# A change to a kernel

A Trainium2 kernel in Tile for eight cores. Each change is traced through the code before it is run; then its result is given, and at the end why.

## The inputs

From the reference program:

~~~python
D_MODEL = 1024
BATCH = 1
SEQ = 512
DEPTH = 1
MLA_HEADS = 8
MLA_NOPE = 64
MLA_ROPE = 32
MLA_V = 64
MLA_QK = MLA_NOPE + MLA_ROPE
MLA_Q_RANK = 384
MLA_KV_RANK = 256
ROPE_THETA = 10000.0
NSA_HEADS = 8
NSA_KV_HEADS = 2
NSA_GROUP = NSA_HEADS // NSA_KV_HEADS
NSA_HEAD_DIM = 64
N_BRANCH = 3
CMP_BLOCK = 32
CMP_STRIDE = 16
CMP_HIDDEN = 128
SEL_BLOCK = 64
SEL_TOP_N = 16
WINDOW = 512
FORCE_SCORE = 1e4
REL_BUCKETS = 32
REL_MAX_DIST = 128
D_FF = 4 * D_MODEL
Q_BLOCK = 128
SEL_Q_BLOCK = 64
EPS = 1e-6
MLA_OUT = MLA_HEADS * MLA_V
NSA_OUT = NSA_HEADS * NSA_HEAD_DIM
MIX_WIDTH = MLA_OUT + NSA_OUT
IN_SPLIT_SIZES = (MLA_Q_RANK, MLA_KV_RANK, MLA_ROPE, NSA_HEADS * NSA_HEAD_DIM,
                  2 * N_BRANCH * NSA_KV_HEADS * NSA_HEAD_DIM, N_BRANCH * NSA_HEADS)
D_IN = sum(IN_SPLIT_SIZES)
kernel_name = "hymba_mla_nsa_hybrid_block"
_drawn_inputs = setup_float32
def setup_float32(seed: int = 0) -> dict:
    key = jax.random.key(0)
    ks = jax.random.split(key, 21)
    L = DEPTH
    def nrm(k, shape, scale):
        return jax.random.normal(k, shape, jnp.float32) * scale
    def gain(k, shape):
        return 1.0 + 0.01 * jax.random.normal(k, shape, jnp.float32)
    return {
        "x": nrm(ks[0], (BATCH, SEQ, D_MODEL), 1.0),
        "ln1_g": gain(ks[1], (L, D_MODEL)),
        "w_in": nrm(ks[2], (L, D_MODEL, D_IN), D_MODEL ** -0.5),
        "mla_cq_norm_g": gain(ks[3], (L, MLA_Q_RANK)),
        "mla_ckv_norm_g": gain(ks[4], (L, MLA_KV_RANK)),
        "mla_w_uq": nrm(ks[5], (L, MLA_Q_RANK, MLA_HEADS * MLA_QK), MLA_Q_RANK ** -0.5),
        "mla_w_ukv": nrm(ks[6], (L, MLA_KV_RANK, MLA_HEADS * (MLA_NOPE + MLA_V)), MLA_KV_RANK ** -0.5),
        "mla_q_gain": gain(ks[7], (L, MLA_QK)),
        "mla_k_gain": gain(ks[8], (L, MLA_QK)),
        "nsa_q_gain": gain(ks[9], (L, NSA_HEAD_DIM)),
        "nsa_k_gain": gain(ks[10], (L, N_BRANCH, NSA_HEAD_DIM)),
        "nsa_cmp_pe": nrm(ks[11], (L, 2, CMP_BLOCK, NSA_HEAD_DIM), 0.1),
        "nsa_cmp_w1": nrm(ks[12], (L, 2, CMP_BLOCK * NSA_HEAD_DIM, CMP_HIDDEN), (CMP_BLOCK * NSA_HEAD_DIM) ** -0.5),
        "nsa_cmp_w2": nrm(ks[13], (L, 2, CMP_HIDDEN, NSA_HEAD_DIM), CMP_HIDDEN ** -0.5),
        "rel_bias": nrm(ks[14], (REL_BUCKETS, NSA_HEADS), 0.5),
        "grp_norm_mla": gain(ks[15], (L, MLA_OUT)),
        "grp_norm_nsa": gain(ks[16], (L, NSA_OUT)),
        "w_o": nrm(ks[17], (L, MIX_WIDTH, D_MODEL), MIX_WIDTH ** -0.5),
        "ln2_g": gain(ks[18], (L, D_MODEL)),
        "w_up": nrm(ks[19], (L, D_MODEL, D_FF), D_MODEL ** -0.5),
        "w_down": nrm(ks[20], (L, D_FF, D_MODEL), D_FF ** -0.5),
    }
def setup_float32(seed=0):
    import zlib
    import numpy as np
    out = dict(_drawn_inputs(seed))
    spreads = {}
    factors = {'ln1_g': 4.749,
     'mla_cq_norm_g': 8.0,
     'mla_ckv_norm_g': 7.623,
     'mla_q_gain': 8.0,
     'mla_k_gain': 8.0,
     'nsa_q_gain': 8.0,
     'nsa_k_gain': 8.0,
     'grp_norm_mla': 8.0,
     'grp_norm_nsa': 8.0,
     'ln2_g': 7.643}
    for name, (base, spread) in spreads.items():
        noise = np.random.default_rng([zlib.crc32(name.encode()), seed]).standard_normal(out[name].shape)
        drawn = base * np.exp(spread * noise) if base else spread * noise
        out[name] = __import__('jax').numpy.asarray(drawn.astype(out[name].dtype))
    for name, factor in factors.items():
        out[name] = (out[name] * factor).astype(out[name].dtype)
    return out
def setup_inputs():
    return {k: jnp.asarray(v).astype(jnp.bfloat16) for k, v in setup_float32(0).items()}
~~~

## The kernel

This version passes the check below. Parts that the changes do not touch are left out, as marked.

~~~python
import math
import ml_dtypes
import numpy as np
import concourse.bass as bass
from concourse import mybir
BF = mybir.dt.bfloat16
F16 = mybir.dt.float16
F32 = mybir.dt.float32
ACT = mybir.ActivationFunctionType
OP = mybir.AluOpType
AX = mybir.AxisListType
EPS = 1e-6
GROUPS = [list(range(8))]
RANKS = ("core_a", "core_b", "hbm")
L = 1024
# ... lines 16 to 62 left out
class Plan:
    HOP = {"P": 0.22, "V": 0.15, "S": 0.15, "G": 0.2, "D": 0.1}
    def __init__(self, nc):
        self.ops, self.tiles, self.decls = [], {}, {}
        self.wr, self.rd, self.users = {}, {}, {}
# ... lines 68 to 70 left out
    def op(self, engs, cost, fn, r, w, at=0.0, lag=0.0):
        if not isinstance(cost, tuple):
            cost = (cost,)
        i = len(self.ops)
        deps = set()
        r, w = r.split(), w.split()
        for n in r:
            assert n in self.wr, n
            deps.add(self.wr[n])
        for n in w:
            if n in self.wr:
                deps.add(self.wr[n])
            deps.update(self.rd.get(n, ()))
        slots = [n for n in dict.fromkeys(r + w) if n[0] in "@#"]
        for n in slots:
            self.users.setdefault(n, []).append(i)
        new = [n for n in w if n[0] in "@#" and n not in self.wr]
        for n in w:
            self.wr[n], self.rd[n] = i, []
        for n in r:
            self.rd.setdefault(n, []).append(i)
        deps.discard(i)
        self.ops.append(dict(e=engs, c=dict(zip(engs, cost)), f=fn, d=deps, s=slots, new=new, at=at, lag=lag))
    def run(self, caps, fill):
        ops = self.ops
        N = len(ops)
        succ = [[] for _ in ops]
        for i, o in enumerate(ops):
            for d in o["d"]:
                succ[d].append(i)
        tail = [0.0] * N
        for i in range(N - 1, -1, -1):
            o = ops[i]
            tail[i] = min(o["c"].values()) + o["lag"] + max([tail[j] + 0.15 for j in succ[i]], default=0.0)
        free = dict.fromkeys("PVSGD", 0.0)
        end, eng = [None] * N, [None] * N
        ring = {p: [] for p in caps}
# ... lines 108 to 113 stand in the diff
                o = ops[i]
# ... lines 115 to 120 stand in the diff
                    if k >= 0:
                        us = self.users[ring[p][k]]
# ... lines 123 to 131 stand in the diff
                    for d in o["d"]:
                        hop = (0.07 if e == "V" else 0.0) if eng[d] == e else self.HOP[eng[d]]
                        t = max(t, end[d] + ops[d]["lag"] + hop)
                    if e != "P":
                        for n in o["s"]:
                            if n[0] == "@" and n in busy and busy[n][1] != e:
                                t = max(t, busy[n][0] + 0.12)
                    best.append((t + o["c"][e], t, e))
                _, t, e = min(best)
                cand.setdefault(e, []).append((t, i))
            assert cand, [ops[i]["s"] for i in left]
            pick = None
            for e, l in cand.items():
                t = min(l)[0]
                t, i = max((x for x in l if x[0] <= t + 0.05), key=lambda x: tail[x[1]])
                if pick is None or t < pick[0]:
# ... lines 148 to 154 stand in the diff
                ring[n.split(".")[0]].append(n)
            if e != "P":
                for n in o["s"]:
                    busy[n] = (end[i], e)
            left.discard(i)
            order.append((i, e, t, gap))
        for i, e, t, gap in order:
            o = ops[i]
# ... lines 163 to 168 stand in the diff
def kernel(tc, ins, outs):
    nc = tc.nc
    V, S, G, P, D = nc.vector, nc.scalar, nc.gpsimd, nc.tensor, nc.sync
    S.preload_act_table_set("natural_log_exp_and_others")
    ET = mybir.EngineType
    with tc.sbuf_pool(name="sb", bufs=1) as sb, tc.sbuf_pool(name="rot", bufs=2) as rot, tc.psum_pool(
        name="ps", bufs=4
    ) as ps, tc.psum_pool(name="pd", bufs=2) as pd, tc.manual_schedule(
        engines={ET.PE, ET.Activation, ET.DVE, ET.Pool, ET.SP}
    ):
        _body(nc, tc, ins, outs[0], V, S, G, P, D, sb, rot, ps, pd)
def _body(nc, tc, ins, out, V, S, G, P, D, sb, rot, ps, pd):
    c_bf, c_oh, c_rope = _consts()
    d_bf, d_oh, d_rope = nc.inline_tensor(c_bf, "cbf"), nc.inline_tensor(c_oh, "coh"), nc.inline_tensor(c_rope, "crope")
    bias_dram = nc.dram_tensor("bias_scratch", [128, L], BF)
    def t_(shape, dt, name, tag=None):
        return sb.tile(shape, dt, name=name, tag=tag or name)
    def bank(shape, dt=F32):
        return ps.tile(shape, dt, name="bank", tag="bank")
    def duo(shape, dt=F32):
        return pd.tile(shape, dt, name="duo", tag="duo")
    def rr(shape, dt, tag, bufs=2):
        return rot.tile(shape, dt, name=tag, tag=tag, bufs=bufs)
    SD, GD, DD = S.dma_start, G.dma_start, D.dma_start
# ... lines 193 to 195 left out
    oh = t_([33, L], BF, "oh")
# ... lines 197 to 201 left out
    w2 = t_([128, 2, 64], BF, "w2")
    x = t_([128, 4, 1024], BF, "x", "a")
    xv = ins["x"][0].rearrange("(t p) d -> p t d", p=128)
    w_in = ins["w_in"][0].rearrange("(k p) c -> p k c", p=128)
    wl = t_([128, 8, 84], F16, "wl")
    wl_r = wl[:].bitcast(BF)
    wn = t_([128, 8, 472], F16, "wn")
    wn_r = wn[:].bitcast(BF)
# ... lines 210 to 214 left out
        DD(out=x[:, t], in_=xv[:, t])
    spid = D.partition_id()
    DD(out=wl_r, in_=w_in[:, :, bass.ds(spid * 84, 84)])
    g64 = (spid // 4) * 64
    def load_kv(col, br, s):
        DD(out=wn_r[:, :, col : col + 64], in_=w_in[:, :, bass.ds(g64 + (1184 + br * 256 + s * 128), 64)])
    DD(out=wn_r[:, :, 0:64], in_=w_in[:, :, bass.ds(spid * 64 + 672, 64)])
# ... lines 222 to 228 left out
    DD(out=oh[:], in_=d_oh[:])
    DD(out=rb[0:32], in_=ins["rel_bias"][:, :])
    DD(out=wkv_r[48:84, 0, 0:128], in_=ukv[0:36])
    DD(out=wkv_r[:, 1:3, 0:128], in_=ukv[36:204].rearrange("(s p) c -> p s c", p=84))
    DD(out=wkv_r[0:52, 3, 0:128], in_=ukv[204:256])
    DD(out=wkv_r[52:84, 3, 128:192], in_=d_bf[0:32, 272:336])
    DD(out=wq_r[:, 0:4], in_=uq[0:336].rearrange("(s p) c -> p s c", p=84))
    DD(out=wq_r[0:48, 4], in_=uq[336:384])
# ... lines 237 to 257 left out
    idb = idt[:]
    tri = cb[:, 0:128]
    latm = cb[:84, 128:144].rearrange("p (s c) -> p s c", c=2)
    wz = t_([128, 512], BF, "wz")
# ... lines 262 to 266 left out
    epst = t_([128, 1], F32, "epst")
# ... lines 268 to 287 left out
    def rstd(dst, src, scale):
        n = src.shape[0]
        S.activation(dst, src, ACT.Ln, bias=epst[:n, :], scale=scale)
        S.activation(dst, dst, ACT.Exp, scale=-0.5)
    def fill(dst, n):
        for i in range(n):
            P.matmul(dst, wz[:, 0:128], wz[:, 0 : dst.shape[-1]], start=True, stop=True, skip_group_check=True)
    pl = Plan(nc)
    T = pl.tiles
    op = pl.op
    def B(name, shape, dt=F32):
        pl.decl("@b." + name, lambda: bank(shape, dt), dt == F32)
    def DU(name, shape, dt=F32):
        pl.decl("@d." + name, lambda: duo(shape, dt), dt == F32)
    def RR(name, pool, shape, dt):
        pl.decl("#" + pool + "." + name, lambda: rr(shape, dt, pool, 2), False)
    def pe(n, cols):
        return n * (max(cols, 64) / 2400 + 0.004) + 0.02
    def cp(e, o, i):
        S.copy(o, i) if e == "S" else (V if e == "V" else G).tensor_copy(o, i)
    def sc(e, o, i, f):
        if e == "S":
            S.activation(o, i, ACT.Copy, scale=f)
        else:
            (V if e == "V" else G).tensor_scalar(o, i, f, None, op0=OP.mult)
    def sqr(e, o, i):
        if e == "S":
            S.activation(o, i, ACT.Square)
        else:
# ... lines 317 to 322 stand in the diff
    P.transpose(p[:], gv1[:], idb[:8, :8])
    V.tensor_copy(gt1[:], p[:])
    xT = t_([128, 8, 512], BF, "xT", "b")
    ss1 = t_([128, 4], F32, "ss1")
    s1 = t_([128, 4], F32, "s1")
    junk = t_([128, 1024], BF, "junk")
    s1bc = t_([128, 512], F32, "s1bc")
# ... lines 330 to 332 left out
    tk = lambda t: slice(128 * t, 128 * t + 128)
    def x_tr(t):
        for u in range(2):
            n = "x%d%d" % (t, u)
            B(n, [128, 4, 128], BF)
            def f(e, u=u, n=n):
                for k in range(4):
                    P.transpose(T["@b." + n][:, k], x[:, t, 128 * (4 * u + k) : 128 * (4 * u + k) + 128], idb)
            op("P", pe(4, 128), f, "", "@b." + n, at=13.3 + 0.45 * t)
            op(
                "VS",
                (0.34, 0.48),
                lambda e, u=u, n=n: cp(e, xT[:, 4 * u : 4 * u + 4, tk(t)], T["@b." + n][:]),
# ... lines 346 to 348 left out
    def gram(t):
        B("g%d" % t, [128, 128])
        def f(e):
            for k in range(8):
                xk = xT[:, k, tk(t)]
                P.matmul(T["@b.g%d" % t][:], xk, xk, start=k == 0, stop=k == 7)
        op("P", pe(8, 128), f, "xT%d0 xT%d1" % (t, t), "@b.g%d" % t)
        op(
            "V",
            0.25,
            lambda e: V.tensor_tensor_reduce(dgf[:, t], T["@b.g%d" % t][:], idf[:], 1.0, 0.0, OP.mult, OP.add, ss1[:, t : t + 1]),
            "@b.g%d" % t,
            "dg%d ss%d" % (t, t),
        )
    for t in range(4):
# ... lines 364 to 373 stand in the diff
    for h in range(2):
        DU("l%d" % h, [84, 2, 128])
        for u in range(2):
            t = 2 * h + u
            def f(e=None, t=t, u=u, h=h):
                for k in range(8):
                    P.matmul(T["@d.l%d" % h][:, u], wl[:, k], xT[:, k, tk(t)], start=k == 0, stop=k == 7)
            op("P", pe(8, 128), f, XT(t) + wl8, "@d.l%d" % h)
        B("sb%d" % h, [128, 2, 128])
        hs = slice(256 * h, 256 * h + 256)
        def f(e=None, h=h):
            for u in range(2):
                P.matmul(T["@b.sb%d" % h][:, u], onesf[:], dgf[:, 2 * h + u], start=True, stop=True)
        op("P", pe(8, 128), f, "dg%d dg%d" % (2 * h, 2 * h + 1), "@b.sb%d" % h)
        op(
            "S",
            0.75,
            lambda e, h=h, hs=hs: rstd(s1bc[:, hs], T["@b.sb%d" % h][:].rearrange("p u q -> p (u q)"), 1.0 / 1024),
            "@b.sb%d" % h,
            "bc%d" % h,
        )
        op(
            "V",
            0.35,
            lambda e, h=h, hs=hs: tt(e, lat_s[:, hs], T["@d.l%d" % h][:].rearrange("p u q -> p (u q)"), s1bc[:84, hs], OP.mult),
            "bc%d @d.l%d" % (h, h),
            "ls%d" % h,
        )
    op("S", 0.35, lambda e: rstd(s1[:], ss1[:], 1.0 / 1024), "ss0 ss1 ss2 ss3", "s1")
    rbb = t_([33, 128], BF, "rbb")
    bfull = t_([128, L], BF, "bfull")
    op("V", 0.14, lambda e: V.tensor_copy(rbb[:], rb[:].to_broadcast([33, 128])), "", "rbb", at=17.5)
# ... lines 406 to 415 left out
    bt = t_([128, 256], BF, "bt")
    bc = t_([31, 512], BF, "bc")
# ... lines 418 to 421 left out
    op("G", 0.35, lambda e: G.tensor_scalar(gsc[:, 0], gb[:, 0], 96**-0.5, None, op0=OP.mult), "", "gs0", at=17.7)
    op("G", 0.2, lambda e: G.tensor_copy(gsc[:, 1], gb[:, 1]), "", "gs1", at=17.7)
    for i in range(2):
        o = 128 * i
        for c, a, b, ra, ga in ((0.35, 0, 64, None, 0), (0.41, 64, 96, 0, 64), (0.28, 96, 112, 32, 80), (0.28, 112, 128, 48, 64)):
            def f(e, i=i, o=o, a=a, b=b, ra=ra, ga=ga):
                dst = tab[:, :, o + a : o + b]
                src = b4(gsc[:, i, ga : ga + b - a], b - a)
                if ra is None:
                    G.tensor_copy(dst, src)
                else:
                    G.tensor_tensor(out=dst, in0=rope[:, :, ra : ra + b - a], in1=src, op=OP.mult)
            op("G", c, f, "gs%d" % i, "tb%d%d" % (i, a))
    TB = " ".join("tb%d%d" % (i, a) for i in range(2) for a in (0, 64, 96, 112))
    st = {}
    def lat_go(e):
        st["c1"] = tc.collective(replica_groups=GROUPS, shared_outs=[lat[:]], sems=1)
        st["c"] = st["c1"].__enter__()
        st["c"].remote_dma_broadcast_einops(lat[:], lat_s[:], remote_sem=st["c"].sems[0], repeat="R p f -> S p R f")
        G.memset(w1[0:1, 0, 0:1], 0.0)
    def lat_wait(e):
        st["c"].wait_inc(st["c"].sems[0], 16, acquire=[lat[:]])
        st["c1"].__exit__(None, None, None)
    w1 = t_([128, 8, 128], BF, "w1")
    op("G", 0.3, lat_go, "ls0 ls1", "LAT gate1", lag=2.3)
# ... lines 447 to 472 stand in the diff
    gto = t_([128, 1], F32, "gto")
    peT = t_([128, 8], F16, "peT")
    B("gv", [128, 40], BF)
    B("gvo", [128, 1], BF)
    B("pe", [128, 8], BF)
    op("P", 0.06, lambda e: P.transpose(T["@b.gv"][:], gv[:], idb[:40, :40]), "", "@b.gv", at=18.6)
    op("VS", (0.12, 0.25), lambda e: cp(e, gt[:], T["@b.gv"][:]), "@b.gv", "gt")
    op("P", 0.06, lambda e: P.transpose(T["@b.gvo"][:], gvo[:], idb[:1, :1]), "", "@b.gvo", at=24)
    op("VS", (0.07, 0.2), lambda e: cp(e, gto[:], T["@b.gvo"][:]), "@b.gvo", "gto")
    op("P", 0.06, lambda e: P.transpose(T["@b.pe"][:], pe_r[:].rearrange("j s d -> j (s d)"), idb[:8, :8]), "", "@b.pe", at=20)
    op("VS", (0.07, 0.2), lambda e: cp(e, peT[:], T["@b.pe"][:]), "@b.pe", "peT")
    op("V", 0.08, lambda e: V.tensor_tensor(out=s1q[:], in0=s1[:], in1=s1[:], op=OP.mult), "s1", "s1q")
    op("V", 0.07, lambda e: V.tensor_scalar(qs[:], gt[:, 24:25], 0.125, None, op0=OP.mult), "gt", "qs")
# ... lines 486 to 488 left out
    gain(wn, "wq", 0, 192, 17.6, (0.18, 0.35), "VS")
    wq8 = " ".join("wq%d" % k for k in range(8))
    for h in range(2):
        pq = "@b.q%d" % h
        B("q%d" % h, [128, 2, 192])
        hs = slice(2 * h, 2 * h + 2)
        for u in range(2):
            def f(e, t=2 * h + u, u=u, pq=pq):
                for k in range(8):
                    P.matmul(T[pq][:, u], xT[:, k, tk(t)], wn[:, k, 0:192], start=k == 0, stop=k == 7)
# ... lines 499 to 508 left out
        V.tensor_tensor(out=nf[:], in0=nf[:], in1=f[:].unsqueeze(2).to_broadcast([128, 4, 3]), op=OP.mult)
# ... lines 510 to 513 left out
        def f(e, t=t):
            V.tensor_tensor(
                out=nh[:, t, 64:256].rearrange("p (c d) -> p c d", c=3),
                in0=T["@b.q%d" % (t // 2)][:, t % 2].rearrange("p (c d) -> p c d", c=3),
                in1=nf[:, t].unsqueeze(2).to_broadcast([128, 3, 64]),
                op=OP.mult,
            )
# ... lines 521 to 529 left out
    for j, (i, o) in enumerate(((0, 0), (64, 128), (128, 64))):
        op(
# ... lines 532 to 536 left out
            at=20,
# ... lines 538 to 551 left out
            def f(e, t=2 * h + u, u=u, pm=pm):
                for s in range(5):
                    P.matmul(T[pm][:, u, 0:128], lat[:, s, tk(t)], wq[:, s], start=s == 0, stop=s == 4)
                for s in range(4):
                    P.matmul(T[pm][:, u, 128:320], lat[:, 4 + s, tk(t)], wkv[:, s], start=s == 0, stop=s == 3)
            op("P", pe(5, 128) + pe(4, 192), f, "lat " + MW, pm)
        for u in range(2):
            def f(e, t=2 * h + u, u=u, pm=pm):
                for s in range(8):
                    P.matmul(T[pm][:, u, 320:322], lsq[:, s, tk(t)], latm[:, s], start=s == 0, stop=s == 7)
# ... lines 562 to 584 left out
    def f(e):
        for t in range(4):
            P.transpose(T["@b.nq"][:, tk(t)], nh[:, t, 0:128], idh[:])
    op("P", pe(4, 128), f, "nhd nh0 nh1 nh2 nh3", "@b.nq")
    def f(e):
        for t in range(4):
            P.transpose(T["@b.nk"][:, tk(t)], nh[:, t, 128:256], idh[:])
# ... lines 592 to 617 left out
    for i, (n, rd) in enumerate((("mq", "qh"), ("mk", "kh kr"))):
        B(n, [96, 512], F16)
        def f(e, i=i, n=n):
            for t in range(4):
                P.transpose(T["@b." + n][:, tk(t)], qkh[:, t, 96 * i : 96 * i + 96], idh[:])
        op("P", pe(4, 128), f, rd, "@b." + n)
        op("VS", (0.34, 0.48), lambda e, i=i, n=n: cp(e, mT[:, i], T["@b." + n][:]), "@b." + n, "mT%d" % i)
    kcT = t_([128, 544], F16, "kcT_raw")
    tx = t_([128, 31, 8], F16, "tx")
    hall = t_([128, 8, 64], F16, "hall")
    gain(wn, "wc", 344, 472, 23, (0.17, 0.3, 0.45))
    wc8 = " ".join("wc%d" % k for k in range(8))
    B("kc", [128, 512])
    def f(e):
        for k in range(8):
            P.matmul(T["@b.kc"][:], wn[:, k, 344:472], xT[:, k], start=k == 0, stop=k == 7)
    op("P", pe(8, 512), f, "".join(XT(t) for t in range(4)) + wc8, "@b.kc")
    op("V", 0.61, lambda e: tt(e, kcT[:, 0:512], T["@b.kc"][:], s1bc[:], OP.mult), "@b.kc bc0 bc1", "kcT")
    def f(e):
        G.tensor_tensor(
            out=tx[:],
            in0=kcT[:, bass.ds((gpid % 4) * 8, 496)].rearrange("p (c j) -> p c j", j=16)[:, :, 0:8],
            in1=peT[:].unsqueeze(1).to_broadcast([128, 31, 8]),
            op=OP.add,
        )
    op("G", 0.9, f, "kcT peT", "tx")
    for s in range(2):
        B("h%d" % s, [128, 31])
    def f(e):
        for j in range(8):
            for s in range(2):
# ... lines 649 to 655 stand in the diff
    wd = t_([128, 16, 1024], BF, "wd")
    wuv = ins["w_up"][0].rearrange("(k p) c -> p k c", p=128)
    wdv = ins["w_down"][0].rearrange("(k p) c -> p k c", p=128)
    def hall_go(e):
        st["h1"] = tc.collective(replica_groups=GROUPS, shared_outs=[hall[:]], sems=1)
        st["h"] = st["h1"].__enter__()
        st["h"].remote_dma_broadcast_einops(hall[:], hp[:], remote_sem=st["h"].sems[0], repeat="R p f -> S p R f")
        G.memset(wu[0:1, 0, 0:1], 0.0)
    def hall_wait(e):
        st["h"].wait_inc(st["h"].sems[0], 16, acquire=[hall[:]])
        st["h1"].__exit__(None, None, None)
    def wu_load(e):
        for h in range(2):
            for i in range(4):
                DD(
                    out=wu[:, 2 * i : 2 * i + 2, 1024 * h : 1024 * h + 1024],
# ... lines 672 to 681 stand in the diff
        B("v%d" % h, [128, 2, 152])
        for u in range(2):
# ... lines 684 to 690 stand in the diff
                "SV",
                (0.26, 0.2),
                lambda e, t=t, u=u, pv=pv: sc(e, vsw[:, :, t, 0:64], T[pv][:, u, 0:128].rearrange("p (a d) -> p a d", a=2), s1[:, t : t + 1]),
                pv + " s1",
                "vs%d" % t,
            )
            op("SV", (0.17, 0.1), lambda e, t=t, u=u, pv=pv: sc(e, gl[:, t], T[pv][:, u, 128:152], s1[:, t : t + 1]), pv + " s1", "gl%d" % t)
    op("S", 0.18, lambda e: S.activation(gl[:], gl[:], ACT.Exp, scale=-1.0), "gl0 gl1 gl2 gl3", "gle")
    def f(e):
        G.tensor_copy(
            gate[:].rearrange("p t b -> p (t b)"),
            gl[:].rearrange("p t (b h) -> p (t b) h", h=8)[:, :, bass.ds(gpid, 1)].rearrange("p a b -> p (a b)"),
        )
    op("G", 0.3, f, "gle", "gate")
    op("V", 0.08, lambda e: V.tensor_scalar(gi[:], gate[:], 1e30, 1.0, op0=OP.min, op1=OP.add), "gate", "gi")
    hs4 = t_([128, 62], F32, "hs4")
    se = t_([128, 62], F32, "silu")
    hid = t_([128, 62], F16, "hid")
# ... lines 709 to 711 left out
    op(
        "V",
        0.35,
        lambda e: V.reduce_sum(hs4[:], hall[:, bass.ds((vpid // 4) * 4, 4), 0:62].rearrange("p r c -> p c r"), axis=AX.X),
        "hall",
        "hs4",
    )
    op("S", 0.15, lambda e: S.activation(se[:], hs4[:], ACT.Exp, scale=-1.0), "hs4", "se0")
    op("V", 0.1, lambda e: V.tensor_scalar(se[:], se[:], 1e30, 1.0, op0=OP.min, op1=OP.add), "se0", "se1")
    op("V", 0.47, lambda e: V.reciprocal(se[:], se[:]), "se1", "se2")
    op("VG", (0.14, 0.25), lambda e: tt(e, hid[:], hs4[:], se[:], OP.mult), "se2 hs4", "hid")
    B("ck", [31, 2, 64])
# ... lines 724 to 730 stand in the diff
    op("S", 0.55, f, "@b.ck", "kss")
    op("VS", (0.14, 0.25), lambda e: cp(e, vc[:, 0:64], T["@b.ck"][:, 1]), "@b.ck", "vc")
    op("VS", (0.2, 0.25), lambda e: sc(e, kch[:], T["@b.ck"][:, 0], kss[:]), "@b.ck kss", "kch")
    B("ckt", [64, 32], F16)
    op("P", 0.06, lambda e: P.transpose(T["@b.ckt"][:, 0:31], kch[:], idh[:31, :31]), "kch", "@b.ckt")
    op("VS", (0.15, 0.25), lambda e: sc(e, kc[0:64], T["@b.ckt"][:, 0:31], gt[0:64, 26:27]), "@b.ckt gt", "kc")
    ocat = t_([128, 4, 128], F16, "ocat")
    oacc = t_([128, 4, 64], F32, "oacc")
    snd = t_([128, 8, 66], F32, "snd")
    rcv = t_([128, 8, 66], F32, "rcv")
    snd_h, rcv_h = snd[:].bitcast(F16), rcv[:].bitcast(F16)
    def scores(p, t, q, kT, bias):
        n = t + 1
        tok = slice(128 * t, 128 * t + 128)
        kw = dict(skip_group_check=True)
        if bias:
            P.matmul(p[:, tok], bt[:, 0:128], idb, start=True, stop=False, **kw)
            if t >= 1:
                P.matmul(p[:, 128 * (t - 1) : 128 * t], bt[:, 128:256], idb, start=False, stop=False, **kw)
            if t >= 2:
                P.matmul(p[:, 0 : 128 * (t - 1)], idb, bfar[:, 0 : 128 * (t - 1)], start=False, stop=False, **kw)
        else:
            P.matmul(p[:, tok], idb, tri, start=True, stop=False, **kw)
        P.matmul(p[:, 0 : 128 * n], q, kT[:, 0 : 128 * n], start=False, stop=True, **kw)
    def nsa(t):
        n = t + 1
        I = "n%d" % t
# ... lines 758 to 763 left out
        ps_, e_, pt_, pT, po = "@d." + I, "#e2." + I, "#pt2." + I, "@b." + I + "t", "@b." + I + "o"
        def f(e):
            for i, q in enumerate((nqlo, nqhi)):
                scores(T[ps_][:, i], t, q[:, tk(t)], nkT, True)
# ... lines 768 to 775 left out
        def f(e):
            for i in range(2):
                S.activation(
                    T[e_][:, i, 0 : 128 * n],
                    T[ps_][:, i, 0 : 128 * n],
                    ACT.Exp,
                    bias=m[:, i : i + 1],
                    accum_out=z[:, i : i + 1],
                )
        op("S", 2 * (0.24 + 0.107 * n), f, ps_ + " m" + I, e_ + " z" + I)
        def f(e):
            for i in range(2):
                for j in range(n):
                    P.transpose(T[pT][:, i, j], T[e_][:, i, 128 * j : 128 * j + 128], idh[:])
        op("P", pe(2 * n, 128), f, e_, pT + " " + pt_)
        op("VS", (0.07 + 0.133 * n, 0.12 + 0.213 * n), lambda e: cp(e, T[pt_][:, :, 0:n], T[pT][:, :, 0:n]), pT, pt_)
        def f(e):
            V.scalar_tensor_tensor(c[:], z[:], 1e-30, gi[:, t, 1:3], op0=OP.max, op1=OP.mult)
            V.reciprocal(c[:], c[:])
        op("V", 0.3, f, "z" + I + " gi", "c" + I)
        def f(e):
            for i in range(2):
                for j in range(n):
                    P.matmul(T[po][:, i], T[pt_][:, i, j], vsw[:, i, j, 0:64], start=j == 0, stop=j == n - 1)
# ... lines 800 to 808 left out
    def mla(t):
        n = t + 1
        I = "m%d" % t
# ... lines 812 to 817 left out
        ps_, e_, pt_, pT, po = "@b.s" + I, "#e1." + I, "#pt1." + I, "@d." + I + "t", "@b." + I + "o"
# ... lines 819 to 833 left out
        def f(e):
            for j in range(n):
                P.transpose(T[pT][:, j], T[e_][:, 128 * j : 128 * j + 128], idh[:])
        op("P", pe(n, 128), f, e_, pT + " " + pt_)
        op("VS", (0.07 + 0.067 * n, 0.1 + 0.107 * n), lambda e: cp(e, T[pt_][:, 0:n], T[pT][:, 0:n]), pT, pt_)
        def f(e):
            V.tensor_scalar(c[:], z[:], 1e-30, None, op0=OP.max)
            V.reciprocal(c[:], c[:])
        op("V", 0.3, f, "z" + I, "c" + I)
        def f(e):
            for j in range(n):
                P.matmul(T[po][:], T[pt_][:, j], vm[:, j, 0:64], start=j == 0, stop=j == n - 1)
# ... lines 846 to 859 left out
    def f(e):
        for t in range(4):
            P.matmul(T["@b.cs"][:, t, 0:31], nqlo[:, tk(t)], kc[:], start=True, stop=False)
            P.matmul(T["@b.cs"][:, t, 0:31], bc[:, tk(t)], idb[:31, :31], start=False, stop=True)
    op("P", pe(8, 64), f, "kc nql BT", "@b.cs")
    op("V", 0.2, lambda e: V.tensor_reduce(mc[:], T["@b.cs"][:, :, 0:31], axis=AX.X, op=OP.max), "@b.cs", "mc0")
    op("V", 0.1, lambda e: V.tensor_scalar(mc[:], mc[:], -1e29, None, op0=OP.max), "mc0", "mc")
    op("V", 0.2, lambda e: tt(e, scs[:], T["@b.cs"][:, :, 0:31], mc[:].unsqueeze(2).to_broadcast([128, 4, 31]), OP.subtract), "@b.cs mc", "scs")
    op("S", 0.2, lambda e: S.activation(ec[:], scs[:], ACT.Exp), "scs", "ec")
    def f(e):
        for t in range(4):
            P.transpose(T["@b.ct"][:, t], ec[:, t], idh[:])
    op("P", pe(4, 128), f, "ec", "@b.ct")
    op("SV", (0.48, 0.34), lambda e: cp(e, pcT[:], T["@b.ct"][:].rearrange("p t q -> p (t q)")), "@b.ct", "pcT")
    def f(e):
        for t in range(4):
            P.matmul(T["@b.co"][:, t], pcT[:, tk(t)], vc[:], start=True, stop=True)
    op("P", pe(4, 65), f, "pcT vc gi", "@b.co")
    def f(e):
        V.scalar_tensor_tensor(cf[:], T["@b.co"][:, :, 64], 1e-30, gi[:, :, 0], op0=OP.max, op1=OP.mult)
        V.reciprocal(cf[:], cf[:])
    op("V", 0.3, f, "@b.co gi", "cf")
    oc = t_([128, 4, 64], F32, "oc")
    for t in range(4):
        op("SV", (0.2, 0.13), lambda e, t=t: sc(e, oc[:, t], T["@b.co"][:, t, 0:64], cf[:, t : t + 1]), "@b.co cf", "ocm%d" % t)
    for t in range(4):
        B("sd%d" % t, [128, 128], F16)
        op("VG", (0.13, 0.25), lambda e, t=t: tt(e, ocat[:, t, 64:128], oc[:, t], oacc[:, t], OP.add), "ocm%d ob%d" % (t, t), "on%d" % t)
        op("P", 0.08, lambda e, t=t: P.transpose(T["@b.sd%d" % t][:], ocat[:, t], idh[:]), "oc%d on%d" % (t, t), "@b.sd%d" % t)
        op(
            "VS",
            (0.26, 0.5),
            lambda e, t=t: sc(e, snd_h[:, 2 * t : 2 * t + 2, 0:128], T["@b.sd%d" % t][:].unsqueeze(1).to_broadcast([128, 2, 128]), gto[:]),
            "@b.sd%d gto" % t,
            "sn%d" % t,
        )
        for a in range(2):
            def f(e, t=t, a=a):
                o, i = snd[:, 2 * t, 64 + a : 65 + a], ocat[:, t, 64 * a : 64 * a + 64]
                if e == "S":
                    S.activation(rr([128, 64], F32, "jka")[:], i, ACT.Square, accum_out=o)
                else:
# ... lines 902 to 989 stand in the diff
~~~

## The check

Each version is built for the chip and then run in the instruction-level simulator with its race detector on. The run must end, and the outputs must be finite and agree with the reference within bounds. A version can fail by a data race, a semaphore race, a deadlock, NaN or inf, wrong values, a read of memory that it has not written, or a refusal by the build. The simulator fills memory that was never written with NaN and refuses most reads of bytes that still belong to an earlier tile. Tile gives a tile its slot at its first write; tiles of one tag take their slots in the order in which the code first writes them, while other ready work may be reordered; a deadlock over slots is found when the kernel is built.

## Change 1, to the kernel above

~~~diff
--- before.py
+++ after.py
@@ -108,6 +108,7 @@
         busy = {}
         order = []
         left = set(range(N))
+        slot = {}
         while left:
             cand = {}
             for i in left:
@@ -115,6 +116,7 @@
                 if any(end[d] is None for d in o["d"]):
                     continue
                 t0 = o["at"]
+                ts = 0.0
                 for n in o["new"]:
                     p = n.split(".")[0]
                     k = len(ring[p]) - caps[p]
@@ -123,9 +125,11 @@
                         if any(end[u] is None for u in us):
                             t0 = None
                             break
-                        t0 = max(t0, max(end[u] for u in us) + 0.2)
+                        ts = max(ts, max(end[u] for u in us) + 0.2)
                 if t0 is None:
                     continue
+                slot[i] = ts
+                t0 = max(t0, ts)
                 best = []
                 for e in o["e"]:
                     t = max(t0, free[e])
@@ -148,7 +152,7 @@
                     pick = (t, e, i)
             t, e, i = pick
             o = ops[i]
-            gap = t - free["P"]
+            gap = t - max(free["P"], slot[i])
             end[i], eng[i] = t + o["c"][e], e
             free[e] = end[i]
             for n in o["new"]:
@@ -163,6 +167,9 @@
             for n in o["new"]:
                 make, f32 = self.decls[n]
                 self.tiles[n] = make()
+            if e == "P" and o["new"] and gap > 0.3:
+                n = o["new"][0]
+                fill(self.tiles[n], n, int((gap - 0.15) / 0.13))
             o["f"](e)
         self.order = order
         self.end = end
@@ -317,6 +324,19 @@
             (V if e == "V" else G).tensor_tensor(out=o, in0=i, in1=i, op=OP.mult)
     def tt(e, o, a, b, f):
         (V if e == "V" else G).tensor_tensor(out=o, in0=a, in1=b, op=f)
+    half = t_([128, 1], F32, "half")
+    V.memset(half[:], 0.5)
+    def slot_fill(tile, name, n):
+        ap = tile[:]
+        if len(ap.shape) > 2:
+            ap = ap.rearrange("p %s -> p (%s)" % (("a b", "a b") if len(ap.shape) == 3 else ("a b c", "a b c")))
+        if tile.dtype != F32:
+            ap = ap.bitcast(F32)
+        w = min(256, ap.shape[1])
+        if w < 128:
+            return
+        for _ in range(n):
+            P.matmul(ap[:, 0:w], wz[:, 0 : ap.shape[0]], wz[:, 0:w], start=True, stop=True, skip_group_check=True)
     gt1 = t_([128, 8], F32, "gt1")
     fill(bank([128, 512])[:], 7)
     p = bank([128, 8], BF)
@@ -364,10 +384,10 @@
         x_tr(t)
     for t in range(4):
         gram(t)
-    def gain(w, name, a, b, at, costs, engs="VSG"):
+    def gain(w, name, a, b, at, costs, engs="VSG", r=""):
         wr = w[:].bitcast(BF)
         for k in range(8):
-            op(engs, costs, lambda e, k=k: sc(e, w[:, k, a:b], wr[:, k, a:b], gt1[:, k : k + 1]), "", "%s%d" % (name, k), at=at)
+            op(engs, costs, lambda e, k=k: sc(e, w[:, k, a:b], wr[:, k, a:b], gt1[:, k : k + 1]), r, "%s%d" % (name, k), at=at)
     gain(wl, "wl", 0, 84, 16.6, (0.16, 0.26), "VS")
     wl8 = " ".join("wl%d" % k for k in range(8))
     XT = lambda t: "xT%d0 xT%d1 " % (t, t)
@@ -447,26 +467,37 @@
     op("G", 0.1, lat_wait, "LAT", "lat")
     xo = t_([128, 1024], BF, "xo")
     wo = t_([128, 8, 1024], BF, "wo")
-    def bias_io(e):
-        DD(out=bias_dram[:, :], in_=bfull[:])
-        DD(out=bt[:], in_=bass.AP(bias_dram, 512, [[L - 1, 128], [1, 256]]))
-        DD(out=bc[:], in_=bass.AP(bias_dram, 481, [[L - 16, 31], [1, 512]]))
-    def loads(e):
-        for s in range(2):
-            DD(out=w1[64 * s : 64 * s + 64], in_=ins["nsa_cmp_w1"][0, s].rearrange("(j d) h -> d j h", d=64))
-        load_kv(192, 1, 1)
-        load_kv(256, 2, 1)
-        DD(out=wn_r[:, :, 320:344], in_=w_in[:, :, 1952:1976])
-        DD(out=w2[:], in_=ins["nsa_cmp_w2"][0].rearrange("s h d -> h s d"))
-        DD(out=xo[:], in_=ins["x"][0, bass.ds((spid // 2) * 128, 128), :])
-        for h in range(2):
-            for c in range(2):
-                DD(
-                    out=wo[64 * h : 64 * h + 64, :, 512 * c : 512 * c + 512],
-                    in_=ins["w_o"][0, 512 * h : 512 * h + 512, 512 * c : 512 * c + 512].rearrange("(h p) c -> p h c", p=64),
-                )
-    op("D", 2.6, bias_io, "bf0 bf1", "BT", lag=2.0)
-    op("D", 2.4, loads, "gate1", "W", lag=1.5)
+    def dma(name, cost, lag, r, *list_):
+        op("D", cost, lambda e: [DD(out=o(), in_=i()) for o, i in list_], r, name, lag=lag)
+    wnc = lambda a, b: (lambda: wn_r[:, :, a:b])
+    wic = lambda br: (lambda: w_in[:, :, bass.ds(g64 + (1184 + br * 256 + 128), 64)])
+    dma("BW", 0.7, 2.2, "bf0 bf1", (lambda: bias_dram[:, :], lambda: bfull[:]))
+    dma(
+        "WV",
+        2.0,
+        2.8,
+        "gate1 BW",
+        (wnc(192, 256), wic(1)),
+        (wnc(256, 320), wic(2)),
+        (wnc(320, 344), lambda: w_in[:, :, 1952:1976]),
+    )
+    dma(
+        "BT",
+        1.4,
+        2.5,
+        "BW WV",
+        (lambda: bt[:], lambda: bass.AP(bias_dram, 512, [[L - 1, 128], [1, 256]])),
+        (lambda: bc[:], lambda: bass.AP(bias_dram, 481, [[L - 16, 31], [1, 512]])),
+    )
+    w1s = lambda s: (lambda: w1[64 * s : 64 * s + 64], lambda: ins["nsa_cmp_w1"][0, s].rearrange("(j d) h -> d j h", d=64))
+    dma("W1", 1.2, 2.5, "BT", w1s(0), w1s(1))
+    dma("W2", 0.6, 2.2, "W1", (lambda: w2[:], lambda: ins["nsa_cmp_w2"][0].rearrange("s h d -> h s d")))
+    dma("XO", 0.6, 2.2, "W2", (lambda: xo[:], lambda: ins["x"][0, bass.ds((spid // 2) * 128, 128), :]))
+    wos = lambda h, c: (
+        lambda: wo[64 * h : 64 * h + 64, :, 512 * c : 512 * c + 512],
+        lambda: ins["w_o"][0, 512 * h : 512 * h + 512, 512 * c : 512 * c + 512].rearrange("(h p) c -> p h c", p=64),
+    )
+    dma("WO", 2.4, 7.0, "XO", *[wos(h, c) for c in range(2) for h in range(2)])
     gt = t_([128, 40], F32, "gt")
     qs = t_([128, 1], F32, "qs")
     s1q = t_([128, 4], F32, "s1q")
@@ -649,7 +680,7 @@
                 P.matmul(
                     T["@b.h%d" % s][:], w1[64 * s : 64 * s + 64, j], tx[64 * s : 64 * s + 64, :, j], start=j == 0, stop=j == 7
                 )
-    op("P", pe(16, 64), f, "tx W", "@b.h0 @b.h1")
+    op("P", pe(16, 64), f, "tx W1", "@b.h0 @b.h1")
     for s in range(2):
         op("SV", (0.1, 0.07), lambda e, s=s: cp(e, hp[:, 31 * s : 31 * s + 31], T["@b.h%d" % s][:]), "@b.h%d" % s, "hp%d" % s)
     wu = t_([128, 8, 2048], BF, "wu", "wu")
@@ -672,10 +703,10 @@
                     in_=wuv[:, 2 * i : 2 * i + 2, 1024 * h : 1024 * h + 1024],
                 )
     op("G", 0.3, hall_go, "hp0 hp1 lat", "HALL gate2", lag=1.2)
-    op("D", 3.0, wu_load, "gate2 W", "WU")
+    op("D", 3.0, wu_load, "gate2 WO", "WU", lag=13.0)
     op("G", 0.1, hall_wait, "HALL", "hall")
     gl = t_([128, 4, 24], F32, "gl")
-    gain(wn, "wv", 192, 344, 26, (0.18, 0.32, 0.5))
+    gain(wn, "wv", 192, 344, 0, (0.18, 0.32, 0.64), r="WV")
     wv8 = " ".join("wv%d" % k for k in range(8))
     for h in range(2):
         pv = "@b.v%d" % h
@@ -684,7 +715,7 @@
             def f(e, t=2 * h + u, u=u, pv=pv):
                 for k in range(8):
                     P.matmul(T[pv][:, u], xT[:, k, tk(t)], wn[:, k, 192:344], start=k == 0, stop=k == 7)
-            op("P", pe(8, 152), f, wv8 + " W", pv)
+            op("P", pe(8, 152), f, wv8, pv)
         for u in range(2):
             t = 2 * h + u
             op(
@@ -724,7 +755,7 @@
     def f(e):
         for s in range(2):
             P.matmul(T["@b.ck"][:, s], hid[:, 31 * s : 31 * s + 31], w2[:, s], start=True, stop=True)
-    op("P", pe(2, 64), f, "hid W", "@b.ck")
+    op("P", pe(2, 64), f, "hid W2", "@b.ck")
     def f(e):
         S.activation(kj[:], T["@b.ck"][:, 0], ACT.Square, accum_out=kss[:])
         rstd(kss[:], kss[:], 1.0 / 64)
@@ -902,88 +933,161 @@
                     V.tensor_tensor_reduce(rr([128, 64], F32, "jkb")[:], i, i, 1.0, 0.0, OP.mult, OP.add, o)
             op("VS", (0.2, 0.34), f, ("on%d" if a else "oc%d") % t, "sa%d%d" % (t, a))
         op("GV", (0.15, 0.07), lambda e, t=t: cp(e, snd[:, 2 * t + 1, 64:66], snd[:, 2 * t, 64:66]), "sa%d0 sa%d1" % (t, t), "sb%d" % t)
-    pl.run({"@b": 4, "@d": 2, "#e2": 2, "#pt2": 2, "#e1": 2, "#pt1": 2}, fill)
-    with tc.collective(replica_groups=GROUPS, shared_outs=[rcv[:]], sems=1) as cc:
-        (r,) = cc.sems
-        cc.remote_dma_broadcast_einops(rcv[:], snd[:], remote_sem=r, rearrange="R p S f -> S p R f")
+    def a2a_go(e):
+        st["a1"] = tc.collective(replica_groups=GROUPS, shared_outs=[rcv[:]], sems=1)
+        st["a"] = st["a1"].__enter__()
+        st["a"].remote_dma_broadcast_einops(rcv[:], snd[:], remote_sem=st["a"].sems[0], rearrange="R p S f -> S p R f")
         G.memset(wd[0:1, 0, 0:1], 0.0)
+    def a2a_wait(e):
+        st["a"].wait_inc(st["a"].sems[0], 16, acquire=[rcv[:]])
+        st["a1"].__exit__(None, None, None)
+    def wd_load(e):
         for h in range(2):
             for i in range(4):
                 DD(
                     out=wd[:, 4 * i : 4 * i + 4, 512 * h : 512 * h + 512],
                     in_=wdv[:, 4 * i : 4 * i + 4, 512 * h : 512 * h + 512],
                 )
-        cc.wait_inc(r, 16, acquire=[rcv[:]])
-    p_o = [duo([128, 2, 512]) for _ in range(2)]
-    def wo_half(c):
-        for h in range(8):
-            for i in range(2):
-                P.matmul(
-                    p_o[c][:, i],
-                    rcv_h[64 * i : 64 * i + 64, h, 0:128],
-                    wo[64 * i : 64 * i + 64, h, 512 * c : 512 * c + 512],
-                    start=h == 0,
-                    stop=h == 7,
-                )
-    fill(bank([128, 512])[:], 8)
+    op("G", 0.3, a2a_go, " ".join("sn%d sb%d" % (t, t) for t in range(4)) + " hall", "RCV gate3", lag=1.0)
+    op("D", 3.0, wd_load, "gate3 WU", "WD", lag=6.0)
+    op("G", 0.1, a2a_wait, "RCV", "rcv")
     so = t_([128, 2], F32, "so")
-    V.reduce_sum(so[:], rcv[:, :, 64:66].rearrange("p r a -> p a r"), axis=AX.X)
-    rstd(so[:], so[:], 1.0 / 512)
-    wo_half(0)
-    wo_half(1)
+    op("V", 0.1, lambda e: V.reduce_sum(so[:], rcv[:, :, 64:66].rearrange("p r a -> p a r"), axis=AX.X), "rcv", "so0")
+    op("S", 0.35, lambda e: rstd(so[:], so[:], 1.0 / 512), "so0", "so")
     xx = t_([128, 2, 1024], F32, "xx", "b")
     x1, xh = xx[:, 0], xx[:, 1]
     x1h = t_([128, 1024], BF, "x1h", "x1h")
-    ss2 = t_([128, 2], F32, "ss2")
+    ss2 = t_([128, 4], F32, "ss2")
     x1T = t_([128, 8, 128], BF, "x1T", "s1bc")
-    p_t = duo([128, 8, 128], BF)
-    for c in range(2):
-        cs = slice(512 * c, 512 * c + 512)
-        tmp = rr([128, 512], F32, "e2")
-        S.activation(tmp[:], p_o[c][:, 1], ACT.Copy, scale=so[:, 1:2])
-        V.scalar_tensor_tensor(x1[:, cs], p_o[c][:, 0], so[:, 0:1], xo[:, cs], op0=OP.mult, op1=OP.add)
-        V.tensor_tensor(out=x1h[:, cs], in0=x1[:, cs], in1=tmp[:], op=OP.add)
-        G.tensor_tensor(out=x1[:, cs], in0=x1[:, cs], in1=tmp[:], op=OP.add)
-        for k in range(4 * c, 4 * c + 4):
-            P.transpose(p_t[:, k], x1h[:, 128 * k : 128 * k + 128], idb)
-        for k in range(4 * c, 4 * c + 4):
-            if k % 2:
-                S.activation(x1T[:, k], p_t[:, k], ACT.Copy, scale=gt[:, 8 + k : 9 + k])
-            else:
-                V.tensor_scalar(x1T[:, k], p_t[:, k], gt[:, 8 + k : 9 + k], None, op0=OP.mult)
-        S.activation(junk[:, cs], x1h[:, cs], ACT.Square, accum_out=ss2[:, c : c + 1])
     s2 = t_([128, 1], F32, "s2")
-    V.tensor_tensor(out=s2[:], in0=ss2[:, 0:1], in1=ss2[:, 1:2], op=OP.add)
-    S.activation(s2[:], s2[:], ACT.Ln, bias=epst[:], scale=1.0 / 1024)
-    S.activation(s2[:], s2[:], ACT.Exp, scale=-1.0)
-    G.tensor_scalar(xh, x1, 0.5, None, op0=OP.mult)
+    for c in range(4):
+        po = "@d.wo%d" % c
+        DU("wo%d" % c, [128, 2, 512])
+        cs = slice(256 * c, 256 * c + 256)
+        def f(e, c=c, po=po, cs=cs):
+            for h in range(8):
+                for i in range(2):
+                    P.matmul(
+                        T[po][:, i, 0:256],
+                        rcv_h[64 * i : 64 * i + 64, h, 0:128],
+                        wo[64 * i : 64 * i + 64, h, cs],
+                        start=h == 0,
+                        stop=h == 7,
+                    )
+        op("P", pe(8, 256), f, "rcv WO", po)
+        op(
+            "V",
+            0.36,
+            lambda e, po=po, cs=cs: V.scalar_tensor_tensor(xh[:, cs], T[po][:, 0, 0:256], so[:, 0:1], xo[:, cs], op0=OP.mult, op1=OP.add),
+            po + " so XO",
+            "u%d" % c,
+        )
+        op(
+            "V",
+            0.36,
+            lambda e, po=po, cs=cs: V.scalar_tensor_tensor(x1[:, cs], T[po][:, 1, 0:256], so[:, 1:2], xh[:, cs], op0=OP.mult, op1=OP.add),
+            po + " so u%d" % c,
+            "x1%d" % c,
+        )
+        op("SV", (0.38, 0.2), lambda e, cs=cs: cp(e, x1h[:, cs], x1[:, cs]), "x1%d" % c, "xb%d" % c)
+        def f(e, c=c, po=po):
+            q = T[po][:, 0, 256:384].bitcast(BF)
+            for k in range(2):
+                P.transpose(q[:, 128 * k : 128 * k + 128], x1h[:, 256 * c + 128 * k : 256 * c + 128 * k + 128], idb)
+        op("P", pe(2, 128), f, "xb%d" % c, po)
+        for k in range(2):
+            op(
+                "VS",
+                (0.19, 0.25),
+                lambda e, c=c, k=k, po=po: sc(
+                    e,
+                    x1T[:, 2 * c + k],
+                    T[po][:, 0, 256:384].bitcast(BF)[:, 128 * k : 128 * k + 128],
+                    gt[:, 8 + 2 * c + k : 9 + 2 * c + k],
+                ),
+                po + " gt",
+                "xk%d" % (2 * c + k),
+            )
+        op(
+            "S",
+            0.5,
+            lambda e, c=c, cs=cs: S.activation(junk[:, cs], x1h[:, cs], ACT.Square, accum_out=ss2[:, c : c + 1]),
+            "xb%d" % c,
+            "sx%d" % c,
+        )
+        op("GS", (0.75, 0.41), lambda e, cs=cs: sc(e, xh[:, cs], x1[:, cs], half[:]), "x1%d" % c, "xh%d u%d" % (c, c))
+    op("V", 0.1, lambda e: V.reduce_sum(s2[:], ss2[:], axis=AX.X), "sx0 sx1 sx2 sx3", "s20")
+    def f(e):
+        S.activation(s2[:], s2[:], ACT.Ln, bias=epst[:], scale=1.0 / 1024)
+        S.activation(s2[:], s2[:], ACT.Exp, scale=-1.0)
+    op("S", 0.35, f, "s20", "s2")
     hT = t_([128, 16, 128], BF, "hT", "c")
     for b in range(4):
-        p = duo([128, 4, 128])
-        for i in range(4):
-            f = 4 * b + i
-            for k in range(8):
-                P.matmul(p[:, i], wu[:, k, 128 * f : 128 * f + 128], x1T[:, k], start=k == 0, stop=k == 7)
-        rl = rr([128, 4, 128], F32, "pt2")
-        S.activation(rl[:], p[:], ACT.Relu)
-        V.tensor_tensor(out=hT[:, 4 * b : 4 * b + 4], in0=rl[:], in1=rl[:], op=OP.mult)
+        B("u%d" % b, [128, 4, 128])
+    for c in range(4):
+        for b in range(4):
+            def f(e, b=b, c=c):
+                for k in (2 * c, 2 * c + 1):
+                    for i in range(4):
+                        v = 4 * b + i
+                        P.matmul(
+                            T["@b.u%d" % b][:, i],
+                            wu[:, k, 128 * v : 128 * v + 128],
+                            x1T[:, k],
+                            start=k == 0 and i == 0,
+                            stop=k == 7,
+                            skip_group_check=True,
+                        )
+            op("P", pe(8, 128), f, "xk%d xk%d WU" % (2 * c, 2 * c + 1), "@b.u%d" % b)
+    for b in range(4):
+        for u in range(2):
+            rl = "#rl.%d%d" % (b, u)
+            RR("%d%d" % (b, u), "rl", [128, 2, 128], F32)
+            def f(e, b=b, u=u, rl=rl):
+                i = T["@b.u%d" % b][:, 2 * u : 2 * u + 2]
+                if e == "S":
+                    S.activation(T[rl][:], i, ACT.Relu)
+                else:
+                    V.tensor_scalar(T[rl][:], i, 0.0, None, op0=OP.max)
+            op("SV", (0.41, 0.34), f, "@b.u%d" % b, rl)
+            op("VG", (0.34, 0.8), lambda e, b=b, u=u, rl=rl: sqr(e, hT[:, 4 * b + 2 * u : 4 * b + 2 * u + 2], T[rl][:]), rl, "hT%d%d" % (b, u))
     ys = t_([128, 1024], BF, "ys")
     ye = t_([128, 8, 1024], BF, "ye", "wu")
     yo = t_([128, 4, 1024], BF, "yo", "a")
-    cuts = [0, 256, 512, 768, 1024]
+    cuts = [0, 320, 640, 896, 1024]
     ov = out[0].rearrange("(g p) d -> p g d", p=128)
-    with tc.collective(replica_groups=GROUPS, shared_outs=[ye[:]], sems=4) as cc:
-        for c, r in enumerate(cc.sems):
-            cs = slice(cuts[c], cuts[c + 1])
-            p = bank([128, 512])
-            w = cuts[c + 1] - cuts[c]
-            for f in range(16):
-                P.matmul(p[:, 0:w], hT[:, f], wd[:, f, cs], start=f == 0, stop=f == 15)
-            V.scalar_tensor_tensor(ys[:, cs], p[:, 0:w], s2[:], xh[:, cs], op0=OP.mult, op1=OP.add)
-            cc.remote_dma_broadcast_einops(ye[:, :, cs], ys[:, cs], remote_sem=r, repeat="R p f -> S p R f")
-        for c, r in enumerate(cc.sems):
-            cs = slice(cuts[c], cuts[c + 1])
-            cc.wait_inc(r, 16, acquire=[ye[:, :, cs]])
-            y2 = ye[:, :, cs].rearrange("p (g u) f -> p g u f", u=2)
-            V.tensor_tensor(out=yo[:, :, cs], in0=y2[:, :, 0], in1=y2[:, :, 1], op=OP.add)
-            D.dma_start(out=ov[:, :, cs], in_=yo[:, :, cs])
+    prev = ""
+    for c in range(4):
+        cs = slice(cuts[c], cuts[c + 1])
+        w = cuts[c + 1] - cuts[c]
+        pd_ = "@d.y%d" % c
+        DU("y%d" % c, [128, 512])
+        for q in range(4):
+            def f(e, c=c, q=q, cs=cs, w=w, pd_=pd_):
+                for v in range(4 * q, 4 * q + 4):
+                    P.matmul(T[pd_][:, 0:w], hT[:, v], wd[:, v, cs], start=v == 0, stop=v == 15)
+            op("P", pe(4, w), f, "WD hT%d0 hT%d1" % (q, q) + prev, pd_)
+        prev = " " + pd_
+        op(
+            "V",
+            0.07 + w / 960,
+            lambda e, cs=cs, w=w, pd_=pd_: V.scalar_tensor_tensor(ys[:, cs], T[pd_][:, 0:w], s2[:], xh[:, cs], op0=OP.mult, op1=OP.add),
+            pd_ + " s2 xh0 xh1 xh2 xh3",
+            "ys%d" % c,
+        )
+        def f(e, c=c, cs=cs):
+            if c == 0:
+                st["y1"] = tc.collective(replica_groups=GROUPS, shared_outs=[ye[:]], sems=4)
+                st["y"] = st["y1"].__enter__()
+            st["y"].remote_dma_broadcast_einops(
+                ye[:, :, cs], ys[:, cs], remote_sem=st["y"].sems[c], repeat="R p f -> S p R f"
+            )
+        op("G", 0.3, f, "ys%d rcv" % c + (" go%d" % (c - 1) if c else ""), "go%d" % c)
+    pl.run({"@b": 4, "@d": 2, "#e2": 2, "#pt2": 2, "#e1": 2, "#pt1": 2, "#rl": 2}, slot_fill)
+    for c, r in enumerate(st["y"].sems):
+        cs = slice(cuts[c], cuts[c + 1])
+        st["y"].wait_inc(r, 16, acquire=[ye[:, :, cs]])
+        y2 = ye[:, :, cs].rearrange("p (g u) f -> p g u f", u=2)
+        V.tensor_tensor(out=yo[:, :, cs], in0=y2[:, :, 0], in1=y2[:, :, 1], op=OP.add)
+        D.dma_start(out=ov[:, :, cs], in_=yo[:, :, cs])
+    st["y1"].__exit__(None, None, None)
~~~

### Trace

1. The hunks in order.
 - `run`: adds the dict `slot`, splits slot-free time `ts` from `t0`, takes `gap` against `slot[i]`, and calls `fill(self.tiles[n], n, ...)` before a PE op that opens a tile.
 - New `half` tile ([128,1] F32) and `slot_fill`, which writes matmuls into a fresh PSUM tile.
 - `gain` gets a read list `r`.
 - `bias_io` and `loads` are replaced by BW, WV, BT, W1, W2, XO and WO on the SP queue.
 - Readers of `W` become readers of `W1`, `W2`, `WO` or `WV`.
 - The tail (all-to-all, w_o, norm, w_up, relu², w_down, sends) moves into the plan; w_o becomes four 256-column pieces on `@d`; new tag `rl`; `ss2` has four columns; `cuts` becomes 0, 320, 640, 896, 1024.

2. Is `slot[i]` always set when it is used? It is assigned just after `if t0 is None: continue`, before op i can enter `cand`, so every picked op has a current value. That closes.

3. What does `slot_fill` write? `n = o["new"][0]`. For the nsa and mla transposes the write list is `pT + " " + pt_`, so entry 0 is the PSUM tile and not the SBUF `#` tile. A [128,2,512] F32 tile gives w=256. A [96,512] F16 tile becomes 256 F32 columns. A [128,2,4,128] F16 tile becomes 512 F32, w=256. Each is at most 1 KiB, within one bank. M is `ap.shape[0]`, and `wz` has 512 columns. The fill precedes the op's own first matmul on the same engine, and the Trainium skill's PSUM page says PSUM writes land in issue order. The op's `start=True`, or its transpose, overwrites. Do fill values survive? The following op writes what its readers read, as it did without the fill. That closes for values.

4. Could the bitcast be illegal? `ap.bitcast(F32)` stands before `if w < 128: return`. `B("gvo", [128, 1], BF)` has one 2-byte element per partition, which is no whole F32. It is reached only if `gap > 0.3` for the op with `at=24`. Whether PE stands idle from 23.7 depends on when `lat` arrives and when the `wc` gains (at 23) end; much of that stretch (lines 499 to 584) is left out. The tiles `gv` (40) and `pe` (8) have even counts. This stays an open possibility, not a finding.

5. The SP loads. BW stores `bfull`; BT reads `bias_dram` and carries reads `BW WV`. WV writes wn columns 192:256, 256:320 and 320:344; the source `g64 + 1184 + br*256 + 128` equals `load_kv(col, br, 1)`. `gain(wn, "wv", 192, 344, ..., r="WV")` is now planned after the load, so it scales loaded bytes. The h matmuls read `W1`, ck reads `W2`, the first residual op reads `XO`, and the w_o matmuls read `WO`. `gate1` still sits on `w1`'s memset; WV does not touch `w1`, and W1 follows the memset in plan order. Each lambda binds its own arguments. That closes.

6. The all-to-all. `a2a_go` reads sn0..3, sb0..3 and hall. snd rows 2t and 2t+1 get F32 columns 0:64 from sn; columns 64:66 come from sa (row 2t) and sb (row 2t+1, which reads both sa). All 8×66 words are written before the send. `hall` orders it after the earlier collective's exit; go0 reads `rcv`, so the y collective opens only after the exit in `a2a_wait`.

7. w_o, c=0 and c=3. `T[po][:, i, 0:256]`: i=0 in the first bank, i=1 in the second, so the K=64 row tiles at partitions 0 and 64 write different banks. That is what the PSUM page's row-tile warning asks for. c=3 covers 768:1024. V forms xh = p0·so0 + xo, then x1 = p1·so1 + xh: one PSUM input each. The later `xh = 0.5·x1` writes `u%d`, so it waits for the x1 op that read xh. GpSimd touches only SBUF there, with `half` an F32 [128,1] scalar.

8. Do the transposes overwrite live sums? They go to words 256:384 of bank 0, viewed as 256 bf16, beside sums in 0:256. The transpose op writes `po`, so it follows both readers (u and x1). The PSUM page says a 2-byte transpose clears the bank's written bits, but both groups have stopped by then. Runs are 128 elements, even and aligned, and the output dtype equals x1h's. xk reads after. V and S reading one bank are serialised by Tile.

9. The w_up accumulation. Each `@b.u%d` is [128,4,128] F32, exactly one bank. Only k=0, i=0 has start. That clears the whole bank's bits; k=0, i=1 finds clear bits and overwrites; k=1 adds. At c=3, k=6 and 7 add and stop. Between passes other matmuls go to the other three banks, so no second start lands here. Four u tiles fill the four `@b` slots, and their predecessors ended before `rcv`. This odd-looking start flag is right.

10. relu and square: `#rl` has cap 2 and tag `rl` with two buffers of 1 KiB; growth is 2 KiB plus `half`, small, and the total cannot be formed. Slices 4b+2u..+2 cover 16 blocks; hT names 00..31 match the y readers.

11. The y chain. c=0: q=0..3 run in order because each writes `@d.y0`; start at v=0, stop at v=15. y1 reads `@d.y0` through `prev`. Does y2 deadlock on y0's slot? It needs y0's users: its matmuls, ys0 and y1's four ops, none of which waits for y2. y3 needs y1's users, which include y2's ops, likewise earlier. No cycle. The widest piece is 320 columns, under 512. ys reads all four xh pieces, so cuts that straddle 256 boundaries are covered.

12. Tag reuse. `xx` takes xT's slot (8192 bytes both); its first write follows rcv, and xT's printed users (q, kc, v matmuls) feed snd or hall. `x1T` takes s1bc (2048 bytes both), last read for kcT, also upstream. `ye` takes wu's slot; go0 needs ys0, hence all hT, hence every wu matmul. `hT`'s partner under `c` is left out.

13. Sends. go1 reads go0, and so on; semaphore c receives piece c only. The waits after `pl.run` take 16 on each of the four semaphores, as the removed loop did, and the exit is last. Norm: four accumulator columns are summed, then Ln with 1/1024 and Exp with -1, the same value.

14. Weighing. No race, lost sum or cycle shows in the printed lines. The riskiest new access is the shared-bank w_up accumulation, closed by `start=k == 0 and i == 0` on a one-bank tile. The remaining risk is the one-element bitcast of `gvo` under a timing condition that cannot be settled here, which would be a build refusal. The forecast is a pass.

Verdict before the run: it passes the check (chance of passing: 72 in 100).

### Result

The version passed the check.

## Why change 1 passed

A near version was refused by the build:

~~~text
AssertionError: scalar_tensor_tensor: in0 and in1 cannot both be in PSUM; an instruction reads at most one non-scalar input from PSUM (copy one to SBUF first)
~~~

From that version to this one:

~~~diff
--- before.py
+++ after.py
@@ -1035,5 +1035,5 @@
                             wu[:, k, 128 * v : 128 * v + 128],
                             x1T[:, k],
-                            start=k == 0,
+                            start=k == 0 and i == 0,
                             stop=k == 7,
                             skip_group_check=True,
@@ -1041,13 +1041,15 @@
             op("P", pe(8, 128), f, "xk%d xk%d WU" % (2 * c, 2 * c + 1), "@b.u%d" % b)
     for b in range(4):
-        op(
-            "V",
-            0.66,
-            lambda e, b=b: V.scalar_tensor_tensor(
-                hT[:, 4 * b : 4 * b + 4], T["@b.u%d" % b][:], 0.0, T["@b.u%d" % b][:], op0=OP.max, op1=OP.mult
-            ),
-            "@b.u%d" % b,
-            "hT%d" % b,
-        )
+        for u in range(2):
+            rl = "#rl.%d%d" % (b, u)
+            RR("%d%d" % (b, u), "rl", [128, 2, 128], F32)
+            def f(e, b=b, u=u, rl=rl):
+                i = T["@b.u%d" % b][:, 2 * u : 2 * u + 2]
+                if e == "S":
+                    S.activation(T[rl][:], i, ACT.Relu)
+                else:
+                    V.tensor_scalar(T[rl][:], i, 0.0, None, op0=OP.max)
+            op("SV", (0.41, 0.34), f, "@b.u%d" % b, rl)
+            op("VG", (0.34, 0.8), lambda e, b=b, u=u, rl=rl: sqr(e, hT[:, 4 * b + 2 * u : 4 * b + 2 * u + 2], T[rl][:]), rl, "hT%d%d" % (b, u))
     ys = t_([128, 1024], BF, "ys")
     ye = t_([128, 8, 1024], BF, "ye", "wu")
@@ -1065,5 +1067,5 @@
                 for v in range(4 * q, 4 * q + 4):
                     P.matmul(T[pd_][:, 0:w], hT[:, v], wd[:, v, cs], start=v == 0, stop=v == 15)
-            op("P", pe(4, w), f, "WD hT%d" % q + prev, pd_)
+            op("P", pe(4, w), f, "WD hT%d0 hT%d1" % (q, q) + prev, pd_)
         prev = " " + pd_
         op(
@@ -1082,5 +1084,5 @@
             )
         op("G", 0.3, f, "ys%d rcv" % c + (" go%d" % (c - 1) if c else ""), "go%d" % c)
-    pl.run({"@b": 4, "@d": 2, "#e2": 2, "#pt2": 2, "#e1": 2, "#pt1": 2}, slot_fill)
+    pl.run({"@b": 4, "@d": 2, "#e2": 2, "#pt2": 2, "#e1": 2, "#pt1": 2, "#rl": 2}, slot_fill)
     for c, r in enumerate(st["y"].sems):
         cs = slice(cuts[c], cuts[c + 1])
~~~

The near version squared the relu in one instruction: `V.scalar_tensor_tensor` took `T["@b.u%d" % b][:]` as both in0 and in1. The message states the rule, one non-scalar PSUM input per instruction, and the PSUM page of the Trainium skill says the same for VectorE. This version reads PSUM once, in `S.activation(T[rl][:], i, ACT.Relu)` or the `V.tensor_scalar` with `OP.max`, and `sqr` then reads only the SBUF tile `T[rl]`. The `#rl` cap of 2 matches the two buffers given by `RR`.

The sums feeding it could break most easily. Four 128-column groups share the one bank of `@b.u%d`, and k=0 runs all four i before k=1. With the near version's `start=k == 0`, the PSUM page says each later start clears the whole bank's written bits. Groups 0 to 2 would then overwrite their k=0 product at k=1, while group 3 keeps it. `start=k == 0 and i == 0` clears once, and i=1 to 3 find clear bits and overwrite. The build refusal came first, so that loss of the k=0 product was not run.

The new w_o ops `V.scalar_tensor_tensor(xh[:, cs], T[po][:, 0, 0:256], ...)` and its partner also read one PSUM tensor each.

The trace in hindsight. The forecast was right. Step 9 decided the accumulation and names the line that keeps it right. Step 7 counted "one PSUM input each" for the w_o ops, which is the rule the near version broke, but step 10 did not apply it to relu and square, where that version failed. Step 6's "go0 reads `rcv`, so the y collective opens only after the exit in `a2a_wait`" speaks of the order of the code: `wait_inc` itself executes nothing, and the name `rcv` orders the issue of the code; a wait also reaches go0 through ys0's data. Step 4's doubt about `gvo` is settled for this build: it was not refused. Steps 4 and 12 rested on left-out lines (499 to 584 for step 4, `hT`'s partner under `c` for step 12). Step 12's list of xT's printed users is short: the `gram` matmuls and the latent matmuls into `@d.l%d` read xT too, and they reach `hall` through `bc`, `ls` and `lat`, so its conclusion stands. Step 9's "other matmuls go to the other three banks" is also too narrow: w_o matmuls and transposes that fall between the passes go to `@d` tiles, which still puts no second start in a u bank.

To carry over. When column groups in one PSUM bank are interleaved over k, check that only the first matmul issued there carries start; when an elementwise step is fused, count its PSUM tensor inputs.
